# A change to a kernel

A Trainium2 kernel in Tile for eight cores. Each change is traced through the code before it is run; then its result is given, and at the end why.

## The inputs

From the reference program:

~~~python
D_MODEL = 1024
BATCH = 1
SEQ = 256
DEPTH = 1
HEAD_DIM = 64
SWA_HEADS = 8
SWA_KV_HEADS = 2
SWA_WINDOW = 128
SWA_BLOCK = 128
MOBA_HEADS = 8
MOBA_BLOCK = 256
MOBA_TOPK = 3
MOBA_Q_CHUNK = 16
N_EXPERTS = 64
TOP_K = 8
N_GROUPS = 8
TOPK_GROUPS = 4
EXPERT_FF = 256
SHARED_FF = 256
ROUTED_SCALE = 2.5
DISPATCH_BLOCK = 128
DEEPNORM_ALPHA = (2.0 * DEPTH) ** 0.25
DEEPNORM_BETA = (8.0 * DEPTH) ** -0.25
LN_EPS = 1e-5
NEG_INF = -1e30
SWA_Q_W = SWA_HEADS * HEAD_DIM
SWA_KV_W = SWA_KV_HEADS * HEAD_DIM
MOBA_W = MOBA_HEADS * HEAD_DIM
IN_COLS = SWA_Q_W + 2 * SWA_KV_W + 3 * MOBA_W + 2 * D_MODEL
kernel_name = "hybrid_swa_moba_gated_moe_deepnorm"
F32 = jnp.float32
_drawn_inputs = setup_float32
def setup_float32(seed: int = 0) -> dict:
    key = jax.random.key(0)
    ks = jax.random.split(key, 18)
    D, L, E, F = D_MODEL, DEPTH, N_EXPERTS, EXPERT_FF
    nrm = jax.random.normal
    col_scale = np.ones((IN_COLS,), np.float32)
    va0 = SWA_Q_W + SWA_KV_W
    col_scale[va0:va0 + SWA_KV_W] = DEEPNORM_BETA
    vb0 = SWA_Q_W + 2 * SWA_KV_W + 2 * MOBA_W
    col_scale[vb0:vb0 + MOBA_W] = DEEPNORM_BETA
    return {
        "x": nrm(ks[0], (BATCH, SEQ, D), F32),
        "w_in": nrm(ks[1], (L, D, IN_COLS), F32) * (D ** -0.5) * jnp.asarray(col_scale),
        "swa_sinks": nrm(ks[2], (L, SWA_HEADS), F32) * 0.5,
        "w_branch_swa": nrm(ks[3], (L, SWA_Q_W, D), F32) * (SWA_Q_W ** -0.5) * DEEPNORM_BETA,
        "w_branch_moba": nrm(ks[4], (L, MOBA_W, D), F32) * (MOBA_W ** -0.5) * DEEPNORM_BETA,
        "w_out": nrm(ks[5], (L, D, D), F32) * (D ** -0.5) * DEEPNORM_BETA,
        "ln1_g": 1.0 + 0.05 * nrm(ks[6], (L, D), F32),
        "ln1_b": 0.02 * nrm(ks[7], (L, D), F32),
        "w_router": nrm(ks[8], (L, D, E), F32) * (D ** -0.5),
        "router_bias": 0.01 * nrm(ks[9], (L, E), F32),
        "w_exp_gate": nrm(ks[10], (L, E, D, F), F32) * (D ** -0.5) * DEEPNORM_BETA,
        "w_exp_up": nrm(ks[11], (L, E, D, F), F32) * (D ** -0.5) * DEEPNORM_BETA,
        "w_exp_down": nrm(ks[12], (L, E, F, D), F32) * (F ** -0.5) * DEEPNORM_BETA,
        "w_sh_gate": nrm(ks[13], (L, D, SHARED_FF), F32) * (D ** -0.5) * DEEPNORM_BETA,
        "w_sh_up": nrm(ks[14], (L, D, SHARED_FF), F32) * (D ** -0.5) * DEEPNORM_BETA,
        "w_sh_down": nrm(ks[15], (L, SHARED_FF, D), F32) * (SHARED_FF ** -0.5) * DEEPNORM_BETA,
        "ln2_g": 1.0 + 0.05 * nrm(ks[16], (L, D), F32),
        "ln2_b": 0.02 * nrm(ks[17], (L, D), F32),
    }
def setup_float32(seed=0):
    import zlib
    import numpy as np
    out = dict(_drawn_inputs(seed))
    spreads = {}
    factors = {'swa_sinks': 8.0, 'router_bias': 2.677, 'ln2_b': 2.881}
    for name, (base, spread) in spreads.items():
        noise = np.random.default_rng([zlib.crc32(name.encode()), seed]).standard_normal(out[name].shape)
        drawn = base * np.exp(spread * noise) if base else spread * noise
        out[name] = __import__('jax').numpy.asarray(drawn.astype(out[name].dtype))
    for name, factor in factors.items():
        out[name] = (out[name] * factor).astype(out[name].dtype)
    return out
def setup_inputs():
    return {k: jnp.asarray(v).astype(jnp.bfloat16) for k, v in setup_float32(0).items()}
~~~

## The kernel

This version passes the check below. Parts that the changes do not touch are left out, as marked.

~~~python
from contextlib import ExitStack
import ml_dtypes
import numpy as np
from concourse import mybir
import concourse.bass as bass
SP8 = ("core_a", "core_b", "hbm")
BF = mybir.dt.bfloat16
F32 = mybir.dt.float32
AL = mybir.AluOpType
AF = mybir.ActivationFunctionType
AX = mybir.AxisListType
ET = mybir.EngineType
ALPHA = float(2.0 ** 0.25)
EPS = 1e-5
NEG = -1e30
GROUPS = [list(range(8))]
CAP = 64
WINDOW = 2400
XCAP = 256 - CAP
N0, N1, N2, N3 = 7, 10, 8, 2
def input_shard_spec():
    return {
        "w_branch_swa": (None, None, SP8),
        "w_branch_moba": (None, None, SP8),
        "w_out": (None, SP8, None),
        "swa_sinks": (None, SP8),
        "w_exp_gate": (None, SP8, None, None),
        "w_exp_up": (None, SP8, None, None),
        "w_exp_down": (None, SP8, None, None),
        "w_sh_gate": (None, None, SP8),
        "w_sh_up": (None, None, SP8),
        "w_sh_down": (None, SP8, None),
    }
def _bf(x):
    return np.asarray(x, np.float32).astype(ml_dtypes.bfloat16)
def _alibi_rows():
    s = (2.0 ** (-8.0 * np.arange(1, 17) / 16)).astype(np.float32)
    parts, rest = [], s.copy()
    for _ in range(3):
        p = rest.astype(ml_dtypes.bfloat16).astype(np.float32)
        parts.append(p)
        rest = rest - p
    pos = np.arange(256, dtype=np.float32)
    t = np.zeros((8, 6, 2, 2, 256), np.float32)
    for c in range(8):
        for h in range(2):
            for i in range(3):
                v = parts[i][c + 8 * h]
                t[c, i, h, 0] = pos
# ... lines 50 to 56 left out
def kernel(tc, ins, outs):
    nc = tc.nc
    pid = nc.partition_id()
    al_d = nc.inline_tensor(_alibi_rows(), name="al_tab")
    PSUM = bass.MemoryType.PSUM
    loads = []
    def ld(out, in_, ns=795):
        q = nc.sync.dma_start(out=out, in_=in_)
        ahead = 0
        for prev, t in reversed(loads):
            if ahead >= WINDOW:
                tc.add_manual_dep(
                    q.ins, prev.ins.name,
                    mybir.DependencyInfo(mybir.DependencyClass.Sync, mybir.DependencyReason.DATA), reason="load pacing")
                break
            ahead += t
        loads.append((q, ns))
        return q
    with tc.tile_pool(name="sb", bufs=1) as sb, tc.tile_pool(name="ps", bufs=1, space=PSUM) as pp, \
            tc.manual_schedule(engines={ET.PE, ET.DVE, ET.Activation, ET.SP, ET.Pool}), \
            ExitStack() as stack:
        SHARE = {"part": "x_sb", "mp": "wqkv", "xg0": "wgt", "hT": "xT", "selw": "xg1"}
        def S(shape, dt=F32, name=None):
            return sb.tile(shape, dt, name=name, tag=SHARE.get(name, name))
        def bank(i, shape, dt=F32, name=None):
            return pp.tile(shape, dt, name=name, tag=f"b{i}")
        x_sb = S([128, 2, 1024], BF, "x_sb")
        win = ins["w_in"][0]
        for c in range(2):
            loads.append((nc.scalar.dma_start(out=x_sb[:, c, :], in_=ins["x"][0, c * 128:(c + 1) * 128, :]), 795))
        alr = S([6, 1152], BF, "alr")
        al = alr[:, 0:1024].rearrange("p (a b f) -> p a b f", a=2, b=2)
# ... lines 89 to 93 left out
        nc.gpsimd.affine_select(out=ident_t[:], in_=ident_t[:], pattern=[[1, 128]],
                                compare_op=AL.is_equal, fill=0.0, base=0, channel_multiplier=-1)
        nc.gpsimd.memset(mask[:], 0.0)
        for at, op, sign in ((0, AL.is_gt, 1), (128, AL.is_ge, -1)):
            nc.gpsimd.affine_select(out=mask[:, at:at + 128], in_=mask[:, at:at + 128], pattern=[[sign, 128]],
                                    compare_op=op, fill=NEG, base=0, channel_multiplier=-sign)
        ident = ident_t[:]
        wqkv = S([128, 8, 384], BF, "wqkv")
        kvh = pid // 4
        for dst, off in (
            (0, pid * 64), (64, pid * 64 + 768),
            (128, kvh * 64 + 512), (192, pid * 64 + 1280),
            (256, kvh * 64 + 640), (320, pid * 64 + 1792),
        ):
            ld(wqkv[:, :, dst:dst + 64], win[:, bass.ds(off, 64)].rearrange("(p k) f -> p k f", p=128), 728)
            if dst == 128:
                ld(alr[:], al_d[bass.ds(pid, 1)][0], 42)
                nc.scalar.dma_start(out=sink_bf[:], in_=ins["swa_sinks"][0:1, 0:1].partition_broadcast(128))
        sel = S([128, 4, 64], BF, "sel")
        xl = S([128, 256], BF, "xl")
        gb = S([128, 2, 8], BF, "gb")
        rowv = S([4, 4, 256], BF, "rowv")
        rb_bf = S([32, 64], BF, "rb_bf")
        rows4 = [(rowv[:, i, :], ins[nm][0].rearrange("(j f) -> j f", j=4), 10)
                 for i, nm in enumerate(("ln1_g", "ln1_b", "ln2_g", "ln2_b"))]
        small = rows4[:2] + [(gb[:, i, :], ins[nm][0].rearrange("(p k) -> p k", k=8), 50) for i, nm in enumerate(("ln1_g", "ln1_b"))]
        wgt = S([128, 8, 256], BF, "wgt")
        for i, base in enumerate((2304, 3328)):
            ld(wgt[:, :, i * 128:(i + 1) * 128], win[:, bass.ds(pid * 128 + base, 128)].rearrange("(p k) f -> p k f", p=128), 1456)
            ld(*small.pop(0))
            ld(*small.pop(0))
        wbr = S([128, 2, 4, 128], BF, "wbr")
        for i, nm in enumerate(("w_branch_swa", "w_branch_moba")):
            ld(wbr[:, i], ins[nm][0].rearrange("(p k) f -> p k f", p=128), 397)
        late = []
        def later(out, in_, ns=795):
            late.append((out, in_, ns))
        def release(after, n):
            for i in range(min(n, len(late))):
                q = ld(*late.pop(0))
                if i == 0 and after is not None:
                    tc.add_manual_dep(
                        q.ins, after.ins.name,
                        mybir.DependencyInfo(mybir.DependencyClass.Sync, mybir.DependencyReason.DATA), reason="load phase")
        wo = S([128, 1024], BF, "wo")
        later(wo[:], ins["w_out"][0])
        wr = S([128, 8, 64], BF, "wr")
        later(wr[:], ins["w_router"][0].rearrange("(p k) f -> p k f", p=128), 400)
        weg, weu, wed = [], [], []
        def load_expert(e, cuts=(2, 2, 2)):
            g = S([128, 8, 256], BF, f"weg{e}")
            u = S([128, 8, 256], BF, f"weu{e}")
            d = S([128, 2, 1024], BF, f"wed{e}")
            for o, nm, t in ((0, "gate", g), (1, "up", u), (2, "down", d)):
                src = ins["w_exp_" + nm][0, e]
                src = src.rearrange("(k p) f -> p k f", p=128) if o == 2 else src.rearrange("(p k) f -> p k f", p=128)
                for i in range(cuts[o]):
                    n = (1024 if o == 2 else 8) // cuts[o]
                    part = (slice(None), slice(None), slice(n * i, n * i + n)) if o == 2 else (slice(None), slice(n * i, n * i + n))
                    later(t[part], src[part], 1588 // cuts[o])
            weg.append(g)
            weu.append(u)
            wed.append(d)
        def insert(at, *what):
            late[at:at] = what
        wsh = S([128, 8, 64], BF, "wsh")
        wsh_in = S([128, 2, 256], BF, "wsh_in")
        wshd = S([32, 1024], BF, "wshd")
        load_expert(0, (4, 2, 4))
        load_expert(1, (2, 2, 4))
        late[2:4] = [(weg[0][:, 0:4, :], ins["w_exp_gate"][0, 0].rearrange("(p k) f -> p k f", p=128)[:, 0:4, :], 795)]
        insert(3, (rb_bf[:], ins["router_bias"][0:1, :].partition_broadcast(32), 23),
               *((wsh_in[:, i, :], ins[nm][0].rearrange("(p k) f -> p (k f)", p=128), 199)
                 for i, nm in enumerate(("w_sh_gate", "w_sh_up"))))
        insert(7, (xl[:], ins["x"][0, bass.ds(pid * 32, 32), :].rearrange("i (j f) -> (i j) f", f=256), 182))
        insert(11, (wshd[:], ins["w_sh_down"][0], 199), rows4[2], rows4[3])
        for e in range(2, 6):
            load_expert(e)
        for e in (6, 7):
            load_expert(e, (2, 2, 0))
        for q in range(4):
            for e in (6, 7):
                later(wed[e][:, :, 256 * q:256 * q + 256],
                      ins["w_exp_down"][0, e].rearrange("(k p) f -> p k f", p=128)[:, :, 256 * q:256 * q + 256], 398)
        release(None, N0)
        att_all = [S([128, 4, 256], BF, f"att_all{i}") for i in range(2)]
        mixr = S([128, 2, 1024], BF, "mixr")
        hall = S([128, 8, 256], BF, "hall")
        wl9 = S([128, 2, 9], F32, "wl9")
        wl = wl9[:, :, 0:8]
        rx = S([128, 2, 1024], BF, "rx")
        oall = S([128, 8, 256], BF, "oall")
        cc = stack.enter_context(tc.collective(
            replica_groups=GROUPS, shared_outs=[t[:] for t in (*att_all, mixr, hall, wl9, rx, oall)], sems=15))
        sems = list(cc.sems)
        def send(out, in_, **kw):
            sem = sems.pop(0)
            return sem, cc.remote_dma_broadcast_einops(out, in_, remote_sem=sem, **kw), out
        def recv(handle):
            sem, inc, out = handle
            cc.wait_inc(sem, inc, acquire=[out])
        wz = S([128, 512], BF, "wz")
        nc.vector.memset(wz[:], 0.0)
        pswarm = bank(5, [128, 512], F32, "pswarm")
        for i in range(5):
            nc.tensor.matmul(pswarm[:], lhsT=wz[:, 0:128], rhs=wz[:], start=True, stop=True)
        warmed = []
        def warm(i, n, w=512):
            t = bank(i, [128, 512], F32, f"warm{len(warmed)}")
            warmed.append(t)
            for _ in range(n):
                nc.tensor.matmul(t[:, 0:w], lhsT=wz[:, 0:128], rhs=wz[:, 0:w], start=True, stop=True)
        ones_bf = S([128, 128], BF, "ones_bf")
        nc.vector.memset(ones_bf[:], 1.0)
        epsc = S([128, 4], F32, "epsc")
        nc.vector.memset(epsc[:], 0.0)
        nc.vector.memset(epsc[:, 1:2], 256 * EPS)
        mhalf = S([128, 1], F32, "mhalf")
# ... lines 212 to 234 left out
        def bias_scores(h):
            p = pss[h]
            nc.tensor.matmul(p[:, 0:128], lhsT=al[:, h, 0, 0:128], rhs=al[:, h, 1, 0:128], start=True, stop=False)
            nc.tensor.matmul(p[:, 128:384], lhsT=al[:, h, 0, 128:256], rhs=al[:, h, 1, :], start=False, stop=False)
            nc.tensor.matmul(p[:, 0:128], lhsT=ident, rhs=mask[:, 128:256], start=False, stop=False)
            if h == 0:
                nc.tensor.matmul(p[:, 128:384], lhsT=ident, rhs=mask[:], start=False, stop=False)
            else:
                nc.tensor.matmul(p[:, 256:384], lhsT=ident, rhs=mask[:, 128:256], start=False, stop=False)
        bias_scores(1)
        for k in range(8):
# ... lines 246 to 251 left out
        nsink = S([128, 1], F32, "nsink")
        nc.gpsimd.tensor_scalar(nsink[:], sink_bf[:], -1.0, None, op0=AL.mult)
        stat_f = S([128, 32, 4], F32, "stat_f")
        nc.gpsimd.memset(stat_f[:], -1.0 / 1024)
        for sign, base in ((1, 0), (-1, 3)):
            nc.gpsimd.affine_select(out=stat_f[:], in_=stat_f[:], pattern=[[-4 * sign, 32], [0, 4]],
                                    compare_op=AL.is_ge, fill=0.0, base=base, channel_multiplier=sign)
        upper = S([128, 128], BF, "upper")
        nc.gpsimd.memset(upper[:], 1.0)
        nc.gpsimd.affine_select(out=upper[:], in_=upper[:], pattern=[[1, 128]],
                                compare_op=AL.is_gt, fill=0.0, base=0, channel_multiplier=-1)
        iom = S([128, CAP], BF, "iom")
        nc.gpsimd.iota(iom[:], [[1, CAP]], base=0, channel_multiplier=0, allow_small_or_imprecise_dtypes=True)
        selw = S([128, 8, 256], BF, "selw")
        nc.gpsimd.memset(selw[:], 1.0)
        nc.gpsimd.affine_select(out=selw[:].rearrange("p r (j m) -> p r j m", j=4), in_=selw[:].rearrange("p r (j m) -> p r j m", j=4),
                                pattern=[[64, 8], [-1, 4], [1, 64]], compare_op=AL.is_equal, fill=0.0, base=0, channel_multiplier=-4)
        for n in (4, 2):
            nc.gpsimd.tensor_tensor(selw[:, 0:n, :], selw[:, 0:n, :], selw[:, n:2 * n, :], op=AL.add)
        nc.gpsimd.tensor_tensor(sel[:].rearrange("p j m -> p (j m)"), selw[:, 0, :], selw[:, 1, :], op=AL.add)
        nm = S([128, 4], F32, "nm")
        sm = S([128, 4], F32, "sm")
        P = S([128, 2, 384], BF, "P")
        es = S([128, 2], F32, "es")
        rinv = S([128, 4], F32, "rinv")
        v_sb = S([128, 2, 128], BF, "v_sb")
        for h in (1, 0):
            lo, hi = 64 * h, 64 * h + 64
            nc.tensor.matmul(pss[h][:, 0:128], lhsT=qT[lo:hi, 0:128], rhs=kT[lo:hi, 0:128], start=False, stop=False)
            nc.tensor.matmul(pss[h][:, 128:384], lhsT=qT[lo:hi, 128:256], rhs=kT[lo:hi, 0:256], start=False, stop=True)
        for h in (1, 0):
            nc.vector.tensor_reduce(nm[:, 2 * h:2 * h + 1], pss[h][:, 0:128], axis=AX.X, op=AL.max, negate=True)
            nc.vector.tensor_reduce(nm[:, 2 * h + 1:2 * h + 2], pss[h][:, 128:384], axis=AX.X, op=AL.max, negate=True)
            if h == 0:
                nc.vector.tensor_scalar(nm[:, 0:2], nm[:, 0:2], nsink[:], None, op0=AL.min)
            nc.scalar.activation(P[:, h, 0:128], pss[h][:, 0:128], AF.Exp, bias=nm[:, 2 * h:2 * h + 1],
                                 accum_out=sm[:, 2 * h:2 * h + 1])
            nc.scalar.activation(P[:, h, 128:384], pss[h][:, 128:384], AF.Exp, bias=nm[:, 2 * h + 1:2 * h + 2],
                                 accum_out=sm[:, 2 * h + 1:2 * h + 2])
        nc.scalar.activation(es[:], nm[:, 0:2], AF.Exp, bias=sink[:])
        for c in range(2):
            for k in range(8):
                nc.tensor.matmul(psv[:, c, :], lhsT=xT[:, k, c * 128:(c + 1) * 128], rhs=wqkv[:, k, 256:384],
                                 start=(k == 0), stop=(k == 7))
        nc.vector.tensor_copy(v_sb[:], psv[:])
        psg = bank(5, [128, 2, 256], F32, "psg")
        def gate(i, ks):
            for k in ks:
                nc.tensor.matmul(psg[:, i, :], lhsT=wgt[:, k, i * 128:(i + 1) * 128], rhs=xT[:, k, :],
                                 start=(k == 0), stop=(k == 7))
        gate(0, range(8))
        PT = S([128, 2, 384], BF, "PT")
        pso = bank(0, [128, 256], F32, "pso")
        att = S([128, 256], BF, "att")
        x1 = {}
        for h in (1, 0):
            if h == 0:
                nc.vector.tensor_add(sm[:, 0:2], sm[:, 0:2], es[:])
            nc.vector.reciprocal(rinv[:, 2 * h:2 * h + 2], sm[:, 2 * h:2 * h + 2])
            nc.vector.tensor_scalar(P[:, h, 0:128], P[:, h, 0:128], rinv[:, 2 * h:2 * h + 1], None, op0=AL.mult)
            nc.vector.tensor_scalar(P[:, h, 128:384], P[:, h, 128:384], rinv[:, 2 * h + 1:2 * h + 2], None, op0=AL.mult)
            ptp = bank(3 + h, [128, 384], BF, f"ptp{h}")
            for i in range(3):
                nc.tensor.transpose(ptp[:, 128 * i:128 * i + 128], P[:, h, 128 * i:128 * i + 128], ident)
            nc.scalar.copy(PT[:, h, :], ptp[:])
            if h == 1:
                gate(1, range(4))
        for h in (1, 0):
            lo, hi = 64 * h, 64 * h + 64
            nc.tensor.matmul(pso[lo:hi, 0:128], lhsT=v_sb[:, 0, lo:hi], rhs=PT[:, h, 0:128], start=True, stop=True)
            nc.tensor.matmul(pso[lo:hi, 128:256], lhsT=v_sb[:, 0, lo:hi], rhs=PT[:, h, 128:256], start=True, stop=False)
            nc.tensor.matmul(pso[lo:hi, 128:256], lhsT=v_sb[:, 1, lo:hi], rhs=PT[:, h, 256:384], start=False, stop=True)
            ev = nc.vector.tensor_copy(att[lo:hi, :], pso[lo:hi, :])
            x1[h] = send(att_all[h][:], att[lo:hi], repeat="R (q k) f -> S (R q) k f", sizes={"q": 16})
            if h == 1:
                gate(1, range(4, 8))
                release(ev, 1)
            else:
                release(ev, N1)
        tg = S([128, 2, 256], F32, "tg")
        for i in range(2):
            nc.scalar.activation(tg[:, i, :], psg[:, i, :], AF.Tanh, scale=0.5)
        nc.scalar.activation(dum[:], tg[:, 0, 0:1], AF.Silu)
        nc.scalar.activation(alpha_i[:], ident, AF.Copy, scale=ALPHA)
        warm(2, 4)
        recv(x1[1])
        recv(x1[0])
        psy = [bank(3 + i, [128, 256], F32, f"psy{i}") for i in range(2)]
        zp = [S([128, 256], F32, f"zp{i}") for i in range(2)]
        for i in (1, 0):
            for k in range(4):
                nc.tensor.matmul(psy[i][:], lhsT=wbr[:, i, k, :], rhs=att_all[i][:, k, :], start=(k == 0), stop=(k == 3))
            nc.vector.scalar_tensor_tensor(zp[i][:], tg[:, i, :], 1.0, psy[i][:], op0=AL.add, op1=AL.mult)
            warm(2, 1 + 2 * (1 - i))
        zT = S([128, 2, 128], BF, "zT")
        za, zb = [t[:].rearrange("p (s c q) -> p c s q", c=2, q=16) for t in zp]
        for c in range(2):
            ev = nc.vector.tensor_add(zT[:, c, :].rearrange("p (s q) -> p s q", q=16), za[:, c], zb[:, c])
        mp = S([128, 2, 1024], BF, "mp")
        x2 = []
        for hf in range(2):
            for c in range(2):
                pm = bank(2 * hf + c, [128, 512], F32, f"pm{hf}{c}")
                nc.tensor.matmul(pm[:], lhsT=zT[:, c, :], rhs=wo[:, 512 * hf:512 * hf + 512], start=True, stop=True)
                if c == 0:
                    ev = nc.vector.tensor_scalar(mp[:, c, 512 * hf:512 * hf + 512], pm[:], 0.5, None, op0=AL.mult)
                else:
                    nc.scalar.mul(mp[:, c, 512 * hf:512 * hf + 512], pm[:], 0.5)
            x2.append(send(mixr[:, :, 512 * hf:512 * hf + 512], mp[:, :, 512 * hf:512 * hf + 512],
                           rearrange="R (S p) c f -> S (R p) c f", sizes={"p": 16}))
        release(ev, N2)
        gbT = S([128, 16], F32, "gbT")
        nc.vector.tensor_scalar(axT[:], xT[:, :, bass.ds(pid * 32, 32)], ALPHA, None, op0=AL.mult)
        nc.vector.tensor_copy(gbT[:], gb[:].rearrange("p a k -> p (a k)"))
        wrg = S([128, 8, 64], F32, "wrg")
        nc.vector.tensor_tensor(wrg[:], wr[:], gbT[:, 0:8].unsqueeze(2).to_broadcast([128, 8, 64]), op=AL.mult)
        psc = bank(7, [128, 2, 64], F32, "psc")
        for i in range(2):
            for k in range(8):
                nc.tensor.matmul(psc[:, i, :], lhsT=gb[:, i, k:k + 1].to_broadcast([128, 128]),
                                 rhs=wr[:, k, :], start=(k == 0), stop=(k == 7))
        cwb = S([128, 2, 64], F32, "cwb")
        nc.scalar.activation(cwb[:, 0, :], psc[:, 0, :], AF.Copy, scale=1.0 / 1024)
        nc.scalar.copy(cwb[:, 1, :], psc[:, 1, :])
        nc.vector.tensor_tensor(wrg[:], wrg[:], cwb[:, 0, :].unsqueeze(1).to_broadcast([128, 8, 64]), op=AL.subtract)
        lnv = S([128, 4, 256], F32, "lnv")
        def spread_rows(i, b, engine_copy):
            pln = bank(b, [128, 2, 256], F32, f"pln{i}")
            for ii in range(2):
                nc.tensor.matmul(pln[:, ii, :], lhsT=jrow, rhs=rowv[:, i + ii, :], start=True, stop=True)
            engine_copy(lnv[:, i:i + 2, :], pln[:])
        spread_rows(0, 5, nc.scalar.copy)
        rb5 = S([32, 64], F32, "rb5")
        nc.vector.tensor_scalar(rb5[:], rb_bf[:], 0.5, None, op0=AL.add)
        every = slice(0, 128)
        stat_m = stat_f[:].rearrange("p a b -> p (a b)")
        pst_of = {}
        for i, rows, lhsT, tag in ((3, slice(0, 32), stat_f[:, :, 0], "t"), (4, every, stat_m, "1")):
            pst_of[tag] = bank(i, [128, 2], F32, "pst" + tag)
            nc.tensor.matmul(pst_of[tag][rows, :], lhsT=lhsT, rhs=epsc[:, 0:2], start=True, stop=False)
        warm(2, 3)
        recv(x2[0])
        def sum_senders(ps, buf, c, js):
            for j in js:
                nc.tensor.matmul(ps[64 * c:64 * c + 64, :], lhsT=sel[:, j, :],
                                 rhs=buf[:, c, 256 * j:256 * j + 256], start=(j == 0), stop=(j == 3))
        def stats(rows, res, ps, r, st):
            nc.vector.scalar_tensor_tensor(r[rows, :], res[rows, :], ALPHA, ps[rows, :], op0=AL.mult, op1=AL.add,
                                           accum_out=st[rows, 0:1])
            nc.scalar.activation(junk[rows, :], r[rows, :], AF.Square, accum_out=st[rows, 1:2])
        def rstd_of(rows, lhsT, st, tag):
            pst = pst_of[tag]
            nc.tensor.matmul(pst[rows, :], lhsT=lhsT, rhs=st[:], start=False, stop=True)
            ms = S([128, 3], F32, "ms" + tag)
            nc.vector.tensor_scalar(ms[rows, 0:2], pst[rows, :], -1.0, None, op0=AL.mult)
            nc.vector.scalar_tensor_tensor(ms[rows, 2:3], ms[rows, 0:1], pst[rows, 0:1], ms[rows, 1:2], op0=AL.mult, op1=AL.add)
            rs = S([128, 1], F32, "rs" + tag)
            nc.gpsimd.tensor_tensor(rs[rows, :], ms[rows, 2:3], mhalf[rows, :], op=AL.pow)
            return ms, rs
# ... lines 411 to 414 left out
        for j in range(4):
            if j == 2:
                warm(2, 1, 128)
                recv(x2[1])
            for c in range(2):
                sum_senders(psm, mixr, c, (j,))
        stats(every, xl, psm, r1, st1)
        psr = bank(0, [128, 8, 32], F32, "psr")
        for k in range(8):
            for c in range(2):
                nc.tensor.matmul(psr[:, k, 16 * c:16 * c + 16], lhsT=mixr[:, c, k:1024:8], rhs=sel[:, 0, 0:64:4], start=True, stop=True)
        warm(2, 1, 256)
        rT = S([128, 8, 32], F32, "rT")
        nc.vector.tensor_tensor(rT[:], psr[:], axT[:], op=AL.add)
        mst, rst = rstd_of(slice(0, 32), stat_f[:, :, 0], st1, "t")
        ms1, rs1 = rstd_of(every, stat_m, st1, "1")
# ... lines 431 to 434 left out
        tm = S([128, 256], F32, "tm")
        nc.vector.scalar_tensor_tensor(tm[:], r1[:], ms1[:, 0:1], lnv[:, 0, :], op0=AL.subtract, op1=AL.mult)
        warm(2, 10)
        lg = S([32, 64], F32, "lg")
        nc.vector.scalar_tensor_tensor(lg[:], psl[:], rst[0:32], cwb[0:32, 1, :], op0=AL.mult, op1=AL.add)
        th = S([32, 64], F32, "th")
        nc.scalar.activation(th[:], lg[:], AF.Tanh, scale=0.5)
        h_bf = S([128, 256], BF, "h_bf")
        ev = nc.vector.scalar_tensor_tensor(h_bf[:], tm[:], rs1[:], lnv[:, 1, :], op0=AL.mult, op1=AL.add)
        x4 = [send(hall[:, 4 * c:4 * c + 4, :], h_bf[64 * c:64 * c + 64, :], repeat="R (p j) f -> S (R p) j f", sizes={"p": 16})
              for c in range(2)]
        release(ev, N3)
        bi = S([32, 8, 8], F32, "bi")
        nc.vector.scalar_tensor_tensor(bi[:].rearrange("p a b -> p (a b)"), th[:], 0.5, rb5[:], op0=AL.mult, op1=AL.add)
        score = S([32, 64], F32, "score")
        nc.scalar.activation(score[:], th[:], AF.Copy, scale=0.5, bias=0.5)
# ... lines 451 to 453 left out
        gs = S([32, 8], F32, "gs")
        nc.vector.tensor_tensor(gs[:].unsqueeze(2), m8[:, :, 0:1], m8[:, :, 1:2], op=AL.add)
        s8 = S([32, 8], F32, "s8")
        nc.vector.max(s8[:], gs[:])
        gm = S([32, 8], F32, "gm")
        nc.vector.tensor_scalar(gm[:], gs[:], s8[:, 3:4], NEG, op0=AL.is_lt, op1=AL.mult)
        bm = S([32, 8, 8], F32, "bm")
        nc.vector.tensor_tensor(bm[:], bi[:], gm[:].unsqueeze(2).to_broadcast([32, 8, 8]), op=AL.add)
        t8 = S([32, 8], F32, "t8")
        ev = nc.vector.max(t8[:], bm[:].rearrange("p a b -> p (a b)"))
        w9 = S([32, 8, 9], F32, "w9")
        wsum = S([32, 1], F32, "wsum")
        nc.vector.scalar_tensor_tensor(w9[:, :, 0:8], bm[:], t8[:, 7:8], score[:].rearrange("p (a b) -> p a b", a=8),
                                            op0=AL.is_ge, op1=AL.mult, accum_out=wsum[:])
        nc.vector.tensor_copy(w9[:, :, 8:9], wsum[:].unsqueeze(1).to_broadcast([32, 8, 1]))
        x5 = send(wl9[:], w9[:].rearrange("p a b -> p (a b)"), rearrange="R (c p) (S e) -> S (R p) c e", sizes={"p": 16, "S": 8})
        release(ev, len(late))
        spread_rows(2, 6, nc.scalar.copy)
        for g in range(2):
            nc.scalar.copy(wsh[:, :, 32 * g:32 * g + 32], wsh_in[:, g, :].rearrange("p (k f) -> p k f", k=8))
        recv(x4[0])
        recv(x4[1])
        recv(x5)
        hall_rows = hall[:].rearrange("p a b -> p (a b)")
        def h_cols(c, k):
            return hall_rows[:, 1024 * c + k:1024 * c + 1024:8]
        hT = S([128, 8, 256], BF, "hT")
        for q in range(4):
# ... lines 482 to 485 left out
            if q == 3:
                m_bf = S([128, 2, 8], BF, "m_bf")
                nc.vector.tensor_scalar(m_bf[:], wl, 0.0, None, op0=AL.is_gt)
                nsel = S([128, 2, 8], F32, "nsel")
                nc.vector.tensor_scalar(nsel[:], wl, 0.0, 1024.0, op0=AL.is_le, op1=AL.mult)
            if q % 2 == 0:
                nc.scalar.copy(hT[:, 2 * q:2 * q + 2, :], pt[:])
            else:
                nc.vector.tensor_copy(hT[:, 2 * q:2 * q + 2, :], pt[:])
        warm(3, 2)
        psrk = bank(1, [128, 2, 8], F32, "psrk")
        nc.tensor.matmul(psrk[:, 0, :], lhsT=upper, rhs=m_bf[:, 0, :], start=True, stop=True)
        nc.tensor.matmul(psrk[:, 1, :], lhsT=upper, rhs=m_bf[:, 1, :], start=True, stop=False)
        nc.tensor.matmul(psrk[:, 1, :], lhsT=ones_bf[:], rhs=m_bf[:, 0, :], start=False, stop=True)
        pssh = bank(4, [64, 256], F32, "pssh")
        for k in range(8):
# ... lines 502 to 505 left out
        rk = S([128, 2, 8], F32, "rk")
        nc.vector.tensor_tensor(rk[:], nsel[:], psrk[:], op=AL.add)
        Pd = S([128, 2, 8, CAP], BF, "Pd")
        for hh in range(2):
            for c in range(2):
                nc.vector.tensor_tensor(
                    Pd[:, c, 4 * hh:4 * hh + 4, :], iom.unsqueeze(1).to_broadcast([128, 4, CAP]),
                    rk[:, c, 4 * hh:4 * hh + 4].unsqueeze(2).to_broadcast([128, 4, CAP]), op=AL.is_equal)
        h_f = S([128, 256], F32, "h_f")
        wri = S([128, 2, 1], F32, "wri")
        nc.vector.reciprocal(wri[:], wl9[:, :, 8:9])
        wl_bf = S([128, 2, 8], BF, "wl_bf")
        nc.vector.scalar_tensor_tensor(wl_bf[:], wl, 2.5, wri[:].to_broadcast([128, 2, 8]), op0=AL.mult, op1=AL.mult)
        sgs = S([64, 256], F32, "sgs")
        nc.scalar.activation(sgs[0:32, :], pssh[0:32, :], AF.Silu)
        ups = S([32, 256], F32, "ups")
        nc.scalar.copy(ups[:], pssh[32:64, :])
        hs = S([32, 256], BF, "hs")
        nc.vector.tensor_tensor(hs[:], sgs[0:32, :], ups[:], op=AL.mult)
        xg = [S([128, 8, 256], BF, f"xg{i}") for i in range(2)]
        for hh in range(2):
# ... lines 527 to 538 left out
        accq = {q: bank(q, [128, 2, 256], F32, f"accq{q}") for q in (2, 3)}
        def accumulate(hf, lhsT, rhs, start=False):
            for c in range(2):
                if hf == 0:
                    nc.tensor.matmul(acc[c][:], lhsT=lhsT(c), rhs=rhs, start=start, stop=False)
                else:
                    for q in (2, 3):
                        nc.tensor.matmul(accq[q][:, c, :], lhsT=lhsT(c), rhs=rhs[:, 256 * q - 512:256 * q - 256],
                                         start=start and c == 0, stop=False)
        for hf in range(2):
            accumulate(hf, lambda c: hs[:, c * 128:(c + 1) * 128], wshd[:, hf * 512:(hf + 1) * 512], start=True)
        nc.vector.scalar_tensor_tensor(h_f[:], tm[:], rs1[:], lnv[:, 1, :], op0=AL.mult, op1=AL.add)
        psw = bank(5, [128, 32], F32, "psw")
        for pr in range(4):
# ... lines 553 to 569 left out
        def gate_up(e):
            pr, i = e // 2, e % 2
            pgu = bank(4 + i, [128, 4, CAP], F32, f"pgu{e}")
            if i == 0:
                hid[pr] = sb.tile([128, 2, 2, CAP], BF, name=f"hid{pr}", tag="hid", bufs=2)
            for m in range(4):
                w = (weg if m < 2 else weu)[e]
                for k in range(8):
                    nc.tensor.matmul(pgu[:, m, :], lhsT=w[:, k, (m % 2) * 128:(m % 2) * 128 + 128],
                                     rhs=xg[pr // 2][:, k, (e % 4) * CAP:(e % 4 + 1) * CAP],
                                     start=(k == 0), stop=(k == 7))
            sg = sb.tile([128, 2, CAP], F32, name=f"sg{e}", tag="sg", bufs=2)
            nc.scalar.activation(sg[:], pgu[:, 0:2, :], AF.Silu)
            nc.vector.tensor_tensor(hid[pr][:, i], sg[:], pgu[:, 2:4, :], op=AL.mult)
        def down(pr, hf):
            if hf == 0:
                y_sb[pr] = sb.tile([128, 1024], BF, name=f"y{pr}", tag="y", bufs=2)
            y = y_sb[pr]
            lo, w = 512 * hf, 512
            if True:
                py = bank(6 + hf, [128, w], F32, f"py{pr}{lo}")
                for f in range(2):
                    for i in range(2):
                        nc.tensor.matmul(py[64 * i:64 * i + 64, :], lhsT=hid[pr][:, i, f, :],
                                         rhs=wed[2 * pr + i][:, f, lo:lo + w], start=(f == 0), stop=(f == 1))
                if hf == 0:
                    nc.scalar.activation(y[:, lo:lo + w], py[:], AF.Copy, scale=wslot[:, pr:pr + 1])
                else:
                    nc.vector.tensor_scalar(y[:, lo:lo + w], py[:], wslot[:, pr:pr + 1], None, op0=AL.mult)
        def scatter(pr, hf):
            accumulate(hf, lambda c: PdT[:, pr, c, :], y_sb[pr][:, hf * 512:(hf + 1) * 512])
        def overflow(e):
            for i, nm in enumerate(("w_exp_gate", "w_exp_up")):
                nc.sync.dma_start(out=(weg, weu)[i][0][:], in_=ins[nm][0, bass.ds(e, 1)].rearrange("e (p k) f -> p (e k) f", p=128))
            nc.sync.dma_start(out=wed[0][:], in_=ins["w_exp_down"][0, bass.ds(e, 1)].rearrange("e (k p) f -> p (e k) f", p=128))
            rkx = sb.tile([128, 2], F32, name="rkx")
            nc.vector.tensor_scalar(rkx[:], rk[:, :, bass.ds(e, 1)].rearrange("p c e -> p (c e)"), float(-CAP), None, op0=AL.add)
            wlx = sb.tile([128, 2], BF, name="wlx")
            nc.vector.tensor_copy(wlx[:], wl_bf[:, :, bass.ds(e, 1)].rearrange("p c e -> p (c e)"))
            Pdx = sb.tile([128, 2, XCAP], BF, name="Pdx")
# ... lines 610 to 612 left out
            xgx = sb.tile([128, 8, XCAP], BF, name="xgx")
# ... lines 614 to 619 left out
            hidx = sb.tile([128, 2, XCAP], BF, name="hidx")
            for f in range(2):
# ... lines 622 to 626 left out
                sgx = sb.tile([128, XCAP], F32, name=f"sgx{f}", tag="sgx")
                nc.scalar.activation(sgx[:], pgx[:, 0, :], AF.Silu)
                nc.vector.tensor_tensor(hidx[:, f, :], sgx[:], pgx[:, 1, :], op=AL.mult)
            for lo in range(0, XCAP, 128):
# ... lines 631 to 636 left out
                wx = sb.tile([128, 1], F32, name=f"wx{lo}", tag="wx")
                nc.vector.tensor_copy(wx[0:n], pwx[0:n])
                PTx = sb.tile([128, 2, 128], BF, name=f"PTx{lo}", tag="PTx")
                nc.vector.tensor_copy(PTx[0:n], ptx[0:n])
                for hf in range(2):
# ... lines 642 to 645 left out
                    yx = sb.tile([128, 512], BF, name=f"yx{lo}{hf}", tag="yx")
                    nc.vector.tensor_scalar(yx[0:n], py[0:n], wx[0:n], None, op0=AL.mult)
                    accumulate(hf, lambda c: PTx[0:n, c, :], yx[0:n])
        def overflows():
            engines = [ET.PE, ET.DVE, ET.Activation, ET.SP, ET.Pool]
            most = nc.values_load(counts[0:1, 8:9], engines=engines, min_val=0, max_val=256)
            with tc.If(most > CAP):
                with tc.For_i(0, 8) as e:
                    n = nc.values_load(counts[0:1, bass.ds(e, 1)], engines=engines, min_val=0, max_val=256)
                    with tc.If(n > CAP):
                        overflow(e)
# ... lines 657 to 659 left out
        def last_down(q):
            lo, n = 256 * q, q
            if n == 0:
                y_sb[3] = sb.tile([128, 1024], BF, name="y3", tag="y", bufs=2)
# ... lines 664 to 672 left out
        def last_scatter(q):
            lo = 256 * q
            for c in range(2):
                dst = acc[c][:, lo:lo + 256] if q < 2 else accq[q][:, c, :]
                nc.tensor.matmul(dst, lhsT=PdT[:, 3, c, :], rhs=y_sb[3][:, lo:lo + 256], start=False,
                                 stop=(q == 1 or (q > 1 and c == 1)))
# ... lines 679 to 699 left out
        def sum2(v, c, j):
            nc.tensor.matmul(ps2[v][64 * c:64 * c + 64, :], lhsT=sel[:, j, :],
                             rhs=rx[:, c, 256 * j + 128 * v:256 * j + 128 * v + 128], start=False, stop=(j == 3))
# ... lines 703 to 738 left out
~~~

## The check

Each version is built for the chip and then run in the instruction-level simulator with its race detector on. The run must end, and the outputs must be finite and agree with the reference within bounds. A version can fail by a data race, a semaphore race, a deadlock, NaN or inf, wrong values, a read of memory that it has not written, or a refusal by the build. The simulator fills memory that was never written with NaN and refuses most reads of bytes that still belong to an earlier tile. Tile gives a tile its slot at its first write; tiles of one tag take their slots in the order in which the code first writes them, while other ready work may be reordered; a deadlock over slots is found when the kernel is built.

## Change 1, to the kernel above

~~~diff
--- before.py
+++ after.py
@@ -4,6 +4,7 @@
 from concourse import mybir
 import concourse.bass as bass
 SP8 = ("core_a", "core_b", "hbm")
+SP4 = ("core_b", "hbm")
 BF = mybir.dt.bfloat16
 F32 = mybir.dt.float32
 AL = mybir.AluOpType
@@ -17,12 +18,12 @@
 CAP = 64
 WINDOW = 2400
 XCAP = 256 - CAP
-N0, N1, N2, N3 = 7, 10, 8, 2
+N0, N1, N2, N3 = 8, 10, 8, 2
 def input_shard_spec():
     return {
-        "w_branch_swa": (None, None, SP8),
-        "w_branch_moba": (None, None, SP8),
-        "w_out": (None, SP8, None),
+        "w_branch_swa": (None, None, SP4),
+        "w_branch_moba": (None, None, SP4),
+        "w_out": (None, SP4, None),
         "swa_sinks": (None, SP8),
         "w_exp_gate": (None, SP8, None, None),
         "w_exp_up": (None, SP8, None, None),
@@ -118,13 +119,15 @@
                  for i, nm in enumerate(("ln1_g", "ln1_b", "ln2_g", "ln2_b"))]
         small = rows4[:2] + [(gb[:, i, :], ins[nm][0].rearrange("(p k) -> p k", k=8), 50) for i, nm in enumerate(("ln1_g", "ln1_b"))]
         wgt = S([128, 8, 256], BF, "wgt")
-        for i, base in enumerate((2304, 3328)):
-            ld(wgt[:, :, i * 128:(i + 1) * 128], win[:, bass.ds(pid * 128 + base, 128)].rearrange("(p k) f -> p k f", p=128), 1456)
+        for i in range(2):
+            ld(wgt[:, 4 * i:4 * i + 4, :], win[:, bass.ds(pid * 256 + 2304, 256)].rearrange("(p k) f -> p k f", p=128)[:, 4 * i:4 * i + 4, :])
             ld(*small.pop(0))
             ld(*small.pop(0))
-        wbr = S([128, 2, 4, 128], BF, "wbr")
-        for i, nm in enumerate(("w_branch_swa", "w_branch_moba")):
-            ld(wbr[:, i], ins[nm][0].rearrange("(p k) f -> p k f", p=128), 397)
+        wbr = S([128, 4, 256], BF, "wbr")
+        with tc.If(pid < 4):
+            nc.sync.dma_start(out=wbr[:], in_=ins["w_branch_swa"][0].rearrange("(p k) f -> p k f", p=128))
+        with tc.If(pid >= 4):
+            nc.sync.dma_start(out=wbr[:], in_=ins["w_branch_moba"][0].rearrange("(p k) f -> p k f", p=128))
         late = []
         def later(out, in_, ns=795):
             late.append((out, in_, ns))
@@ -135,8 +138,7 @@
                     tc.add_manual_dep(
                         q.ins, after.ins.name,
                         mybir.DependencyInfo(mybir.DependencyClass.Sync, mybir.DependencyReason.DATA), reason="load phase")
-        wo = S([128, 1024], BF, "wo")
-        later(wo[:], ins["w_out"][0])
+        wo = S([128, 2, 1024], BF, "wo")
         wr = S([128, 8, 64], BF, "wr")
         later(wr[:], ins["w_router"][0].rearrange("(p k) f -> p k f", p=128), 400)
         weg, weu, wed = [], [], []
@@ -161,12 +163,12 @@
         wshd = S([32, 1024], BF, "wshd")
         load_expert(0, (4, 2, 4))
         load_expert(1, (2, 2, 4))
-        late[2:4] = [(weg[0][:, 0:4, :], ins["w_exp_gate"][0, 0].rearrange("(p k) f -> p k f", p=128)[:, 0:4, :], 795)]
-        insert(3, (rb_bf[:], ins["router_bias"][0:1, :].partition_broadcast(32), 23),
+        late[1:3] = [(weg[0][:, 0:4, :], ins["w_exp_gate"][0, 0].rearrange("(p k) f -> p k f", p=128)[:, 0:4, :], 795)]
+        insert(2, (rb_bf[:], ins["router_bias"][0:1, :].partition_broadcast(32), 23),
                *((wsh_in[:, i, :], ins[nm][0].rearrange("(p k) f -> p (k f)", p=128), 199)
                  for i, nm in enumerate(("w_sh_gate", "w_sh_up"))))
-        insert(7, (xl[:], ins["x"][0, bass.ds(pid * 32, 32), :].rearrange("i (j f) -> (i j) f", f=256), 182))
-        insert(11, (wshd[:], ins["w_sh_down"][0], 199), rows4[2], rows4[3])
+        insert(6, (xl[:], ins["x"][0, bass.ds(pid * 32, 32), :].rearrange("i (j f) -> (i j) f", f=256), 182))
+        insert(10, (wshd[:], ins["w_sh_down"][0], 199), rows4[2], rows4[3])
         for e in range(2, 6):
             load_expert(e)
         for e in (6, 7):
@@ -175,8 +177,9 @@
             for e in (6, 7):
                 later(wed[e][:, :, 256 * q:256 * q + 256],
                       ins["w_exp_down"][0, e].rearrange("(k p) f -> p k f", p=128)[:, :, 256 * q:256 * q + 256], 398)
+        insert(0, *((wo[:, i, :], ins["w_out"][0, 128 * i:128 * i + 128, :], 795) for i in range(2)))
         release(None, N0)
-        att_all = [S([128, 4, 256], BF, f"att_all{i}") for i in range(2)]
+        att_all = S([128, 4, 256], BF, "att_all")
         mixr = S([128, 2, 1024], BF, "mixr")
         hall = S([128, 8, 256], BF, "hall")
         wl9 = S([128, 2, 9], F32, "wl9")
@@ -184,7 +187,7 @@
         rx = S([128, 2, 1024], BF, "rx")
         oall = S([128, 8, 256], BF, "oall")
         cc = stack.enter_context(tc.collective(
-            replica_groups=GROUPS, shared_outs=[t[:] for t in (*att_all, mixr, hall, wl9, rx, oall)], sems=15))
+            replica_groups=GROUPS, shared_outs=[t[:] for t in (att_all, mixr, hall, wl9, rx, oall)], sems=15))
         sems = list(cc.sems)
         def send(out, in_, **kw):
             sem = sems.pop(0)
@@ -301,9 +304,7 @@
                                  start=(k == 0), stop=(k == 7))
         gate(0, range(8))
         PT = S([128, 2, 384], BF, "PT")
-        pso = bank(0, [128, 256], F32, "pso")
-        att = S([128, 256], BF, "att")
-        x1 = {}
+        att = S([64, 2, 4, 256], BF, "att")
         for h in (1, 0):
             if h == 0:
                 nc.vector.tensor_add(sm[:, 0:2], sm[:, 0:2], es[:])
@@ -318,15 +319,17 @@
                 gate(1, range(4))
         for h in (1, 0):
             lo, hi = 64 * h, 64 * h + 64
-            nc.tensor.matmul(pso[lo:hi, 0:128], lhsT=v_sb[:, 0, lo:hi], rhs=PT[:, h, 0:128], start=True, stop=True)
-            nc.tensor.matmul(pso[lo:hi, 128:256], lhsT=v_sb[:, 0, lo:hi], rhs=PT[:, h, 128:256], start=True, stop=False)
-            nc.tensor.matmul(pso[lo:hi, 128:256], lhsT=v_sb[:, 1, lo:hi], rhs=PT[:, h, 256:384], start=False, stop=True)
-            ev = nc.vector.tensor_copy(att[lo:hi, :], pso[lo:hi, :])
-            x1[h] = send(att_all[h][:], att[lo:hi], repeat="R (q k) f -> S (R q) k f", sizes={"q": 16})
+            pso = bank(1 - h, [64, 256], F32, f"pso{h}")
+            nc.tensor.matmul(pso[:, 0:128], lhsT=v_sb[:, 0, lo:hi], rhs=PT[:, h, 0:128], start=True, stop=True)
+            nc.tensor.matmul(pso[:, 128:256], lhsT=v_sb[:, 0, lo:hi], rhs=PT[:, h, 128:256], start=True, stop=False)
+            nc.tensor.matmul(pso[:, 128:256], lhsT=v_sb[:, 1, lo:hi], rhs=PT[:, h, 256:384], start=False, stop=True)
+            nc.vector.tensor_copy(att[:, h, 0, :], pso[:])
+            ev = nc.vector.tensor_copy(att[:, h, 1:4, :], att[:, h, 0:1, :].to_broadcast([64, 3, 256]))
             if h == 1:
                 gate(1, range(4, 8))
                 release(ev, 1)
             else:
+                x1 = send(att_all[:], att[:].rearrange("p b s f -> p (b s) f"), rearrange="R (q k) S f -> S (R q) k f", sizes={"q": 16})
                 release(ev, N1)
         tg = S([128, 2, 256], F32, "tg")
         for i in range(2):
@@ -334,29 +337,26 @@
         nc.scalar.activation(dum[:], tg[:, 0, 0:1], AF.Silu)
         nc.scalar.activation(alpha_i[:], ident, AF.Copy, scale=ALPHA)
         warm(2, 4)
-        recv(x1[1])
-        recv(x1[0])
+        recv(x1)
         psy = [bank(3 + i, [128, 256], F32, f"psy{i}") for i in range(2)]
-        zp = [S([128, 256], F32, f"zp{i}") for i in range(2)]
-        for i in (1, 0):
+        zT = S([128, 2, 2, 128], BF, "zT")
+        for i in range(2):
             for k in range(4):
-                nc.tensor.matmul(psy[i][:], lhsT=wbr[:, i, k, :], rhs=att_all[i][:, k, :], start=(k == 0), stop=(k == 3))
-            nc.vector.scalar_tensor_tensor(zp[i][:], tg[:, i, :], 1.0, psy[i][:], op0=AL.add, op1=AL.mult)
-            warm(2, 1 + 2 * (1 - i))
-        zT = S([128, 2, 128], BF, "zT")
-        za, zb = [t[:].rearrange("p (s c q) -> p c s q", c=2, q=16) for t in zp]
-        for c in range(2):
-            ev = nc.vector.tensor_add(zT[:, c, :].rearrange("p (s q) -> p s q", q=16), za[:, c], zb[:, c])
+                nc.tensor.matmul(psy[i][:], lhsT=wbr[:, k, 128 * i:128 * i + 128], rhs=att_all[:, k, :], start=(k == 0), stop=(k == 3))
+            tgv, psv_, = (t.rearrange("p (s c q) -> p c s q", c=2, q=16) for t in (tg[:, i, :], psy[i][:]))
+            nc.vector.scalar_tensor_tensor(zT[:, i].rearrange("p c (s q) -> p c s q", q=16), tgv, 1.0, psv_, op0=AL.add, op1=AL.mult)
         mp = S([128, 2, 1024], BF, "mp")
         x2 = []
         for hf in range(2):
-            for c in range(2):
-                pm = bank(2 * hf + c, [128, 512], F32, f"pm{hf}{c}")
-                nc.tensor.matmul(pm[:], lhsT=zT[:, c, :], rhs=wo[:, 512 * hf:512 * hf + 512], start=True, stop=True)
+            pm = [bank((2 * hf + c, 7)[hf == 1 and c == 1], [128, 512], F32, f"pm{hf}{c}") for c in range(2)]
+            for i in range(2):
+                for c in range(2):
+                    nc.tensor.matmul(pm[c][:], lhsT=zT[:, i, c, :], rhs=wo[:, i, 512 * hf:512 * hf + 512], start=(i == 0), stop=(i == 1))
+            for c in range(2):
                 if c == 0:
-                    ev = nc.vector.tensor_scalar(mp[:, c, 512 * hf:512 * hf + 512], pm[:], 0.5, None, op0=AL.mult)
+                    ev = nc.vector.tensor_scalar(mp[:, c, 512 * hf:512 * hf + 512], pm[c][:], 0.5, None, op0=AL.mult)
                 else:
-                    nc.scalar.mul(mp[:, c, 512 * hf:512 * hf + 512], pm[:], 0.5)
+                    nc.scalar.mul(mp[:, c, 512 * hf:512 * hf + 512], pm[c][:], 0.5)
             x2.append(send(mixr[:, :, 512 * hf:512 * hf + 512], mp[:, :, 512 * hf:512 * hf + 512],
                            rearrange="R (S p) c f -> S (R p) c f", sizes={"p": 16}))
         release(ev, N2)
~~~

### Trace

1. The diff, hunk by hunk.
 - `SP4` is new. `w_branch_swa`, `w_branch_moba` and `w_out` become four-way shards. `N0` goes from 7 to 8.
 - `wgt` is loaded as two k-halves of 256 columns at `pid * 256 + 2304`.
 - `wbr` becomes [128,4,256] and is filled inside `tc.If(pid < 4)` or `tc.If(pid >= 4)`.
 - `wo` becomes [128,2,1024]. Its two loads go to the front of `late`, and the other `late` indices drop by one.
 - `att_all` becomes one tile, and the collective lists six outputs.
 - `att` becomes [64,2,4,256], `pso` becomes two tiles in banks 0 and 1, and one send replaces two.
 - `zp` goes, `zT` becomes [128,2,2,128], two `warm` calls go, and `pm11` moves to bank 7.

2. Shards. `SP8` orders (core_a, core_b, hbm). The passing code pairs shard `pid` of `w_branch_*` with gate columns `pid * 128`, so shards follow pid with core_a leading. Dropping core_a gives pid mod 4, assuming each axis has two values, which 8 shards over three axes fit. The branch shard is [512,256], and `"(p k) f -> p k f"` with p=128 gives [128,4,256], equal to `wbr`. The `w_out` shard is 256 rows, read as `128 * i:128 * i + 128`, i=0,1. Shapes agree.

3. Do the gate columns match the shard? The input widths put the gates at 512+256+1536 = 2304 and 3328. pid 0 reads 2304, pid 3 reads 3072..3327, pid 4 reads 3328, pid 7 reads 4096..4351. So cores 0-3 hold swa gate block pid and cores 4-7 hold moba gate block pid-4. That is the same branch the If picks and the same block as pid mod 4. `gate(i)` uses columns i*128 of all eight k, and the two loads write k 0..3 and 4..7. Every byte has a writer.

4. The If blocks. Can `wbr` be read unwritten? `pid < 4` and `pid >= 4` partition the cores, so exactly one DMA runs on each. `pid` already serves SP in `bass.ds` and DVE in `axT`, so the value exists on engines. Tile draws the read dependency from the PE matmuls on `wbr` and owns its semaphores, the skipped branch included; the kernel's existing `tc.If(most > CAP)` is of the same form. The later `ld` calls take manual dependencies on loads issued before the Ifs. Those edges point backwards in program order, so they form no cycle. How the builder lowers such an edge across blocks is something the Trainium skill does not say; no printed line shows a failure.

5. `late` indices. At the splice, `late[0]` is `wr`, and `late[1:3]` are gate parts k 0:2 and 2:4 of expert 0 (cuts 4). They are replaced by one load of 0:4, covering the same bytes. Insert positions 2, 6 and 10 equal the old 3, 7 and 11 without `wo`. After `insert(0, ...)` the list starts wo0, wo1, wr, gate 0:4, rb, wsh_in twice, gate 4:6. Releasing 8 gives the old seven plus the second `wo` load. Later releases keep their contents, and the last one takes `len(late)`. Nothing is lost.

6. The attention matmuls. h=1 writes `pso` in bank 0 and h=0 in bank 1, each [64,256]. Columns 0:128 are finished with start and stop. The second start at 128:256 clears only the bits in that bank and quadrants; by the Trainium skill's PSUM page the data stays. The third matmul adds onto columns whose bits the second one set, so the sums are right.

7. Is bank 1 free? Its earlier tile is declared in lines left out. Tag `b1` makes `pso0` wait for that tile's readers. Old `pm01` needed the same slot after psy, and every printed line between the two places touches only banks 0, 2, 3, 4 and 5. So no earlier b1 tile has a use left there, and no cycle arises.

8. `att` contents. `att[:, h, 0, :]` is copied from PSUM, then slots 1..3 are written from `att[:, h, 0:1, :].to_broadcast([64, 3, 256])`. Source and destination are disjoint, and Tile orders the DVE read after the write. Both h passes finish before the send in the h=0 branch, so all 8 x 256 columns have been written.

9. Routing. `"p b s f -> p (b s) f"` gives S = 4b+s: S 0..3 is h=0, S 4..7 is h=1. h=0 is swa, because only it takes the sink. Destination partition R*16+q and slot k hold head row q*4+k, so global row R*64+q*4+k equals p*4+k in `wbr`. A middle example: R=3, q=5, k=2 gives p=53 and row 214 = 192+22. The R prefix and an S in the free axes already occur in the `mixr` and `wl9` sends. One semaphore fewer is popped from 15. `recv(x1)` acquires `att_all[:]` before the matmuls read it.

10. z. `psy[i]` takes banks 3 and 4 after `ptp0` and `ptp1`. The DVE op reads one SBUF and one PSUM input, which the PSUM page allows. Is a three-free-dimension view legal? The Trainium skill's DVE page on scalar operands calls a tensor_tensor layout three 3-D patterns, and the SBUF page keeps the channel count outside the step/count pairs. `(s c q)` viewed as c,s,q has counts 2,8,16 and steps 16,32,1, so three pairs suffice. `tgv, psv_,` unpacks two items.

11. Tokens and the output product. Token s*32+c*16+q lands in `zT[:, i, c, s*16+q]`, the old order. `pm[c]` accumulates i=0 (start) and i=1 (stop) over the two row blocks of `wo`. Each c has its own bank, so interleaving the two groups clears nothing. Summing eight senders gives swa plus moba, the old sum split over cores. Rounding each branch to bf16 separately is small beside the existing bf16 steps.

12. Bank 7. `pm11` is written, then read by `nc.scalar.mul`; `psc` in bank 7 comes later in code and waits for it. The earlier bank 7 tile is not printed, but the printed lines before `pm11` in this stretch use no other b7 tile. `pm10` in bank 2 follows the `warm` tile. The removed `warm` calls read only `wz`, so no needed wait goes with them. `ev` is assigned in the mp loop before `release(ev, N2)`.

13. Space per partition: att +3584, att_all -2048, wo +2048, zp -2048, zT +512, net +2048 bytes. The total cannot be formed with lines left out.

14. Forecast: no fault follows from the printed lines. The riskiest new access is the PE read of `wbr`, written under one of two Ifs. The complementary conditions close it, with Tile's dependency on `wbr`. What remains open is how the builder carries manual load edges across those blocks, and the 2 KiB growth. The version is expected to pass.

Verdict before the run: it passes the check (chance of passing: 76 in 100).

### Result

The version was refused by the build.

~~~text
AssertionError: scalar_tensor_tensor: in0 lowers to [[512, 128], [16, 2], [32, 8], [1, 16]], which has 3 free dimensions of more than one element; the compiler back end takes at most two besides the partition dimension (contiguous dimensions merge: slice or rearrange the operand so that they do, or issue one scalar_tensor_tensor per outer index) (the compiler back end: "ScalarTensorTensor instruction requires 2D or 3D inputs")
~~~

## Trying a fix

The message refuses `in0` of a `scalar_tensor_tensor`, which lowers to `[[512, 128], [16, 2], [32, 8], [1, 16]]`. The 512 is the row of `tg` and 128 the partitions; c, s and q follow with counts 2, 8, 16. That is the new `tgv`: `"p (s c q) -> p c s q"` puts step 16 outside step 32, so no two dimensions merge. Step 10 counted these three pairs and took a tensor_tensor layout as licence; this instruction takes at most two. `psv_` has the same shape; the output merges back. The old `tensor_add` took one c at a time through `za[:, c]`. A repair that keeps `scalar_tensor_tensor` must bring each operand to at most two free dimensions with the same token order. One instruction per c does so without a scratch tile. No other printed `scalar_tensor_tensor` needs three.

~~~diff
--- before.py
+++ after.py
@@ -345,5 +345,6 @@
                 nc.tensor.matmul(psy[i][:], lhsT=wbr[:, k, 128 * i:128 * i + 128], rhs=att_all[:, k, :], start=(k == 0), stop=(k == 3))
             tgv, psv_, = (t.rearrange("p (s c q) -> p c s q", c=2, q=16) for t in (tg[:, i, :], psy[i][:]))
-            nc.vector.scalar_tensor_tensor(zT[:, i].rearrange("p c (s q) -> p c s q", q=16), tgv, 1.0, psv_, op0=AL.add, op1=AL.mult)
+            for c in range(2):
+                nc.vector.scalar_tensor_tensor(zT[:, i, c, :].rearrange("p (s q) -> p s q", q=16), tgv[:, c], 1.0, psv_[:, c], op0=AL.add, op1=AL.mult)
         mp = S([128, 2, 1024], BF, "mp")
         x2 = []
~~~

Each input becomes [p, 8, 16] with steps 32 and 1, two free dimensions, and the two calls write the disjoint halves c=0 and c=1 of `zT[:, i]`. Token s*32+c*16+q still lands at s*16+q. No tile, bank or semaphore is added. The refusal came while the kernel was being traced, so later stages are untested: the manual load edges across the two `tc.If` blocks and the 2 KiB of growth may still fail. A pass is somewhat likelier than not. Chance of passing: 64 in 100.

The patched version passed the check.

The run confirms the patch: the version passes, so neither the load edges across the two `tc.If` blocks nor the 2 KiB of growth fails the check; it was not run on a chip. The fault is cured for the check, with one more instruction per `i` and nothing of the change given up. "The refusal came while the kernel was being traced" is unshown: the result says only that the build refused it.

## Why change 1 failed

The deciding rule comes from the message: `scalar_tensor_tensor` takes at most two free dimensions of more than one element after contiguous ones merge, and an outer dimension merges only when its step equals the inner step times the inner count. Before the change its tensor operands there were contiguous [128, 256] views, and the permutation was left to a `tensor_add` per `c`, whose views had two free dimensions.

On a chip. The build refuses this version, so no program exists and nothing reaches a chip.

The trace in hindsight. Step 10 went wrong. It counted correctly, then concluded "three pairs suffice". Its support was the Vector engine page's `s3s3d3_tt`, a layout that by that page has no immediate, while this line passes the immediate `1.0`. A layout of one instruction does not settle the limit of another.

The printed code gave a hint: the removed lines kept `scalar_tensor_tensor` on contiguous operands and split the permuted add by `c`, and the other printed uses of the instruction need at most two free dimensions. That suggests the limit without proving it.

Step 14 then expected a pass on the strength of step 10, named the `wbr` read under the Ifs as the riskiest access, and left open the load edges across those blocks and the growth of step 13. The patched version leaves all of these as they were and passes.

To carry over. When a change gives `scalar_tensor_tensor` a rearranged, sliced or broadcast operand, write each operand's step and count pairs, drop those with a count of one, merge those that are contiguous, and check that at most two free dimensions remain.
